# A change to a kernel

A Trainium2 kernel in Tile. Each change is traced through the code before it is run; then its result is given, and at the end why.

## The inputs

From the reference program:

~~~python
D_MODEL = 1024
BATCH = 1
SEQ = 256
DEPTH = 1
FOX_HEADS = 8
FOX_HEAD_DIM = 64
FOX_WIDTH = FOX_HEADS * FOX_HEAD_DIM
RET_HEADS = 4
RET_HEAD_DIM = 128
RET_WIDTH = RET_HEADS * RET_HEAD_DIM
MIX_WIDTH = FOX_WIDTH + RET_WIDTH
D_FF = 4 * D_MODEL
Q_BLOCK = 128
RET_CHUNK = 128
ROPE_BASE = 10000.0
EPS = 1e-6
N_MOD = 6
IN_COLS = 4 * FOX_WIDTH + FOX_HEADS + 4 * RET_WIDTH
DEPTH_2 = 2
NSA_HEADS = 8
NSA_KV_GROUPS = 2
NSA_HPG = NSA_HEADS // NSA_KV_GROUPS
NSA_HEAD_DIM = 64
NSA_WIDTH = NSA_HEADS * NSA_HEAD_DIM
NSA_KV_WIDTH = NSA_KV_GROUPS * NSA_HEAD_DIM
NSA_N_KV = 6
CMP_BLOCK = 32
CMP_STRIDE = 16
SEL_BLOCK = 64
SEL_TOP_N = 16
WINDOW = 512
NSA_QBLOCK = 64
POOL_WINDOWS = (2, 4, 8, 16)
POOL_GROUPS = len(POOL_WINDOWS)
POOL_WIDTH = D_MODEL - NSA_WIDTH
POOL_GROUP_DIM = POOL_WIDTH // POOL_GROUPS
A_IN = NSA_WIDTH + NSA_N_KV * NSA_KV_WIDTH + 3 * NSA_HEADS + POOL_WIDTH
GLA_HEADS = 4
GLA_KEY_WIDTH = D_MODEL // 2
GLA_VAL_WIDTH = D_MODEL
GLA_GATE_RANK = 16
def setup_inputs(seed=0):
    out = dict(first_inputs(seed))
    for name, value in second_inputs(seed + 1).items():
        if name != "x":
            out[name + "_2"] = value
    return out
def setup_inputs(seed=0):
    import zlib
    import numpy as np
    out = dict(_drawn_inputs(seed))
    spreads = {}
    factors = {'q_norm_gain': 8.0,
     'k_norm_gain': 8.0,
     'fox_out_gain': 8.0,
     'ret_out_gain': 7.239,
     'a_cmp_pos_2': 7.672,
     'a_cmp_b1_2': 54.69,
     'c_gate_b_2': 5.543}
    for name, (base, spread) in spreads.items():
        noise = np.random.default_rng([zlib.crc32(name.encode()), seed]).standard_normal(out[name].shape)
        drawn = base * np.exp(spread * noise) if base else spread * noise
        out[name] = __import__('jax').numpy.asarray(drawn.astype(out[name].dtype))
    for name, factor in factors.items():
        out[name] = (out[name] * factor).astype(out[name].dtype)
    return out
~~~

## The kernel

This version passes the check below. Parts that the changes do not touch are left out, as marked.

~~~python
# ... lines 1 to 4 stand in the diff
import concourse.tile as tile
from concourse import mybir
from concourse._compat import with_exitstack
F32 = mybir.dt.float32
F32R = mybir.dt.float32r
BF16 = mybir.dt.bfloat16
U8 = mybir.dt.uint8
AF = mybir.ActivationFunctionType
ALU = mybir.AluOpType
AX = mybir.AxisListType
PSUM = bass.MemoryType.PSUM
P = 128
D = 1024
KT = 8
ALPHA = 4 ** 0.25
EPS = 1e-6
# ... lines 21 to 38 stand in the diff
V_END = V_B1 + 2
@with_exitstack
def net(ctx: ExitStack, tc: tile.TileContext, a: dict, out: bass.AP):
    nc = tc.nc
    nc.scalar.preload_act_table_set("natural_log_exp_and_others")
    one = ctx.enter_context(tc.tile_pool(name="one", bufs=1))
    wp = ctx.enter_context(tc.tile_pool(name="wp", bufs=1))
    sp = ctx.enter_context(tc.tile_pool(name="sp", bufs=1))
    ps = ctx.enter_context(tc.tile_pool(name="ps", bufs=1, space=PSUM))
    uid = [0]
    def nm(s):
# ... lines 50 to 57 stand in the diff
        def close(self):
            self.guard.__exit__(None, None, None)
    def sm(n, s="sm", p=P):
        return sp.tile([P, 32], F32, tag="sm", bufs=24, name=nm(s))[:p, :n]
    def yt(s="y"):
        return sp.tile([P, 1024], F32, tag="y", bufs=2, name=nm(s))
    def natt(s="nat"):
        return sp.tile([P, 1024], F32, tag="nat", bufs=2, name=nm(s))
    def h32t():
        return sp.tile([P, 512], F32, tag="h32", bufs=2, name=nm("h32"))
    def xt(s="x"):
        return sp.tile([P, 1024], F32, tag="x", bufs=2, name=nm(s))
    def actT(s):
        return sp.tile([P, KT, 256], F32R, tag="actT", bufs=4, name=nm(s))
    def bank(tag):
        return lambda s="b": ps.tile([P, 512], F32, tag=tag, bufs=2, name=nm(s))
    bankA, bankO, bankL, bankT = (bank(t) for t in "AOLT")
    V, S, G, T = nc.vector, nc.scalar, nc.gpsimd, nc.tensor
    def tt(o, x, y, op, e=None):
        (e or V).tensor_tensor(o, x, y, op=op)
    def mm(o, l, r, start, stop):
        T.matmul(o, l, r, start=start, stop=stop)
    def mm3(o, lhs, rhs, start, stop):
        (lh, ll), (rh, rl) = lhs, rhs
        mm(o, lh, rl, start, False)
        mm(o, ll, rh, False, False)
        mm(o, lh, rh, False, stop)
    cst = one.tile([P, C_END], F32, name="cst")
    vec = one.tile([P, V_END], F32, name="vec")
    xs = [xt("x0"), xt("x1")]
    nc.sync.dma_start(vec, a["vec"])
    for t in range(2):
        nc.sync.dma_start(xs[t], a["x"][t * P:(t + 1) * P, :])
    nc.sync.dma_start(cst[:, :C_BTRI], a["cst"][:, :C_BTRI])
    ident = cst[:, C_ID:C_ID + P]
    tri = cst[:, C_TRI:C_TRI + P]
    ones = cst[:, C_ONE:C_ONE + P]
    identb = one.tile([P, P], BF16, name="identb")
    maskb = one.tile([P, P], BF16, name="maskb")
    glam = one.tile([P, P], U8, name="glam")
    def load(src, n):
# ... lines 99 to 106 stand in the diff
        return hi, lo
    def split(raw, n, e=None):
        hi, lo = wtile(n)
        S.copy(hi, raw)
        tt(lo, raw, hi.bitcast(F32), ALU.subtract, e)
        return hi, lo
    def rstd(v, n):
        y = sm(n, "rs")
        w = sm(n, "rw")
        S.activation(w, v, AF.Ln)
        S.activation(y, w, AF.Exp, scale=-0.5)
        if n == 1:
            V.tensor_scalar(w, y, y, v, op0=ALU.mult, op1=ALU.mult)
        else:
            tt(w, y, y, ALU.mult)
            tt(w, w, v, ALU.mult)
        V.tensor_scalar(w, w, -0.5, 1.5, op0=ALU.mult, op1=ALU.add)
        r = sm(n, "rr")
        tt(r, y, w, ALU.mult)
        return r
    def bc(v, n):
        return v.unsqueeze(2).to_broadcast([v.shape[0], v.shape[1], n])
    def g3(x, k):
        return x.rearrange("p (k n) -> p k n", k=k)
    def transposes(src, n=4):
        pt = bankT()
        for i in range(n):
            T.transpose(pt[:, i * P:(i + 1) * P], src[:, i * P:(i + 1) * P], ident)
        return pt
    def split_T(src, t, hi, lo, g=None, b=None, k0=0, nk=8):
        for h in range(nk // 4):
            pt = g3(transposes(src[:, h * 512:(h + 1) * 512]), 4)
            ks = slice(k0 + 4 * h, k0 + 4 * h + 4)
            ho, lo_ = hi[:, ks, t * P:(t + 1) * P], lo[:, ks, t * P:(t + 1) * P]
            if g is None:
                S.copy(ho, pt)
                tt(lo_, pt, ho.bitcast(F32), ALU.subtract)
                continue
            h32 = g3(h32t(), 4)
            tt(h32, pt, bc(g[:, ks], P), ALU.mult)
            if b is not None:
                tt(h32, h32, bc(b[:, ks], P), ALU.add)
            S.copy(ho, h32)
            tt(lo_, h32, ho.bitcast(F32), ALU.subtract)
    def pair(hi, lo, k, t):
        return hi[:, k, t * P:(t + 1) * P], lo[:, k, t * P:(t + 1) * P]
# ... lines 153 to 162 stand in the diff
    def proj_ts(h, us, t, bank=bankA):
        acc = bank("pj")
        for k in range(KT):
            mm3(acc[:, :us.ncol], pair(*h, k, t), us.get(k), k == 0, k == KT - 1)
        return acc
    def proj_ws(h, src, idx, bank=bankA):
        acc = bank("pw")
        for j in range(2):
            hi, lo = unit(src[idx + j, :, :1024], 1024)
            hi, lo = g3(hi, KT), g3(lo, KT)
            o = acc[:, j * 256:(j + 1) * 256]
            for k in range(KT):
                mm(o, hi[:, k], h[1][:, k], k == 0, False)
                mm(o, lo[:, k], h[0][:, k], False, False)
                mm(o, hi[:, k], h[0][:, k], False, k == KT - 1)
        return g3(acc, 2)
    cs = one.tile([P, 8], F32, name="cs")
    e8 = sm(8)
    S.activation(e8, vec[:, V_C:V_C + 8], AF.Exp, scale=-1.0)
    V.tensor_scalar(e8, e8, 1.0, None, op0=ALU.add)
# ... lines 183 to 193 stand in the diff
        S.activation(junk, x, AF.Square, accum_out=ss)
        v = sm(1)
        V.tensor_scalar(v, ss, 1.0 / D, EPS, op0=ALU.mult, op1=ALU.add)
        return rstd(v, 1)
    p0 = Scratch("p0")
    hA = (actT("hAh"), actT("hAl"))
# ... lines 200 to 202 left out
    ffp = bankT("ffp")
    def ada_load(kb):
        raws[kb] = [p0("ra0", 1024, 6) for _ in range(2)]
# ... lines 206 to 211 left out
    def weights(kb):
        e = G if kb < KT - 1 else V
        ws = wts[kb] = []
        for raw, n in zip(wraw.pop(kb), (1024, 512)):
            hi, lo = wtile(n)
            S.copy(hi, raw)
            for c in range(0, n, 512):
                cs_ = slice(c, c + 512)
# ... lines 220 to 229 left out
    def modulate(kb):
        accA = ada.pop(kb)
        pm = bankT("pm")
        for j in range(2):
            mm(pm[:, j:j + 1], accA[:, j * P:(j + 1) * P], ones[:, 0:1], True, True)
        for j in range(2):
            S.activation(modc[:, j * 8 + kb:j * 8 + kb + 1], pm[:, j:j + 1], AF.Identity,
                         bias=modb[:, j * 8 + kb:j * 8 + kb + 1])
# ... lines 238 to 244 left out
    def project(kb):
        cols = wts.pop(kb)
# ... lines 247 to 264 left out
    with tc.manual_schedule():
        rs = [rms_scale(xs[t], t) for t in range(2)]
        xn = [p0("xn", 1024, 2) for _ in range(2)]
# ... lines 268 to 281 left out
        for kb in range(KT):
# ... lines 283 to 292 left out
            if kb + 2 < KT:
                ada_fma(kb + 2)
            if kb + 1 < KT:
                low(kb + 1)
            if kb + 2 < KT:
                weights(kb + 2)
    nc.sync.dma_start(cst[:, C_BTRI:], a["cst"][:, C_BTRI:])
    G.tensor_copy(identb, ident)
    G.tensor_copy(maskb, cst[:, C_MASK:C_MASK + P])
    G.tensor_copy(glam, cst[:, C_GLA:C_GLA + P])
    p0.close()
# ... lines 304 to 310 stand in the diff
                V.tensor_scalar(acc, raw, c, None, op0=ALU.mult)
            else:
# ... lines 313 to 332 stand in the diff
    gq = one.tile([P, 1], F32, name="gq")
    V.tensor_scalar(gq[0:64], vec[0:64, V_GQ:V_GQ + 1], 0.125, None, op0=ALU.mult)
    V.tensor_scalar(gq[64:66], vec[64:66, V_GQ:V_GQ + 1], 1.0, None, op0=ALU.mult)
    logf, fqT, fkT, fv = {}, {}, {}, {}
    def fox_in(t):
        fft = p1("fft", P, 1, p=8)
        V.tensor_copy(fft, ffp[0:8, t * P:(t + 1) * P])
        res = p1("aug", 1056, 2).rearrange("p (j h n) -> p j h n", j=2, h=8)
        for j in range(2):
            V.memset(res[:, j, :, 64 + j], 1.0)
            S.copy(res[:, j, :, 0:64], g3(accs[t, j], 8))
        fv[t] = p1("fv", 512, 2)
# ... lines 345 to 351 left out
        S.activation(w, w, AF.Exp, scale=-1.0)
        S.activation(w, w, AF.Ln, bias=1.0)
        lf = one.tile([P, 8], F32, name=f"logf{t}")
        V.scalar_tensor_tensor(lf, z, 0.0, w, op0=ALU.min, op1=ALU.subtract)
        logf[t] = lf
        ss = sm(16)
# ... lines 358 to 375 left out
        for j, (d, g) in enumerate(((fqT, gq), (fkT, vec[:, V_GK:V_GK + 1]))):
            d[t] = p1("fT", 1024, 4)
            for h in range(2):
                pt = bankT("fpt")
# ... lines 380 to 385 left out
        S.activation(o, src, AF.Exp, scale=-1.0)
        S.activation(o, o, AF.Ln, bias=1.0)
        S.activation(o, o, AF.Exp, scale=-1.0)
        return o
    def fox_core(t):
        nk = t + 1
# ... lines 392 to 394 left out
        for b in range(8 // hb):
# ... lines 396 to 405 left out
            for i in range(hb):
                h = b * hb + i
                S.activation(g3(p, hb)[:, i], g3(lg, hb)[:, i], AF.Exp, bias=nmx[:, i:i + 1],
                             accum_out=rs[:, h:h + 1])
            pt = transposes(p)
# ... lines 411 to 422 left out
        ss = sm(8)
        V.tensor_reduce(ss, g3(sq, 8), axis=AX.X, op=ALU.add)
# ... lines 425 to 440 left out
    def ret_rope(t, j, acc):
# ... lines 442 to 450 left out
        pt = transposes(o)
        rT[t, j] = p1("rT", 512, 4)
        S.copy(rT[t, j], pt)
    def ret_core(t):
        sts = []
        sbs = p1("aug", 1056, 2)
        for m in range(t + 1):
            st = bankL("st")
            for h in range(4):
                hs = slice(h * P, (h + 1) * P)
# ... lines 461 to 465 left out
        for h in range(4):
            hs = slice(h * P, (h + 1) * P)
# ... lines 468 to 470 left out
    def head_rms(o, nh, inv, eps, sq, ro):
        S.activation(sq, o, AF.Square)
        ss = sm(nh)
        V.tensor_reduce(ss, g3(sq, nh), axis=AX.X, op=ALU.add)
        V.tensor_scalar(ss, ss, inv, eps, op0=ALU.mult, op1=ALU.add)
        r = rstd(ss, nh)
        tt(g3(ro, nh), g3(o, nh), bc(r, 512 // nh), ALU.mult)
        return ro
    def ret_out(t, ro, rg):
        s = sigmoid(rg, p1("sig", 512, 1))
        tt(s, s, rg, ALU.mult)
        tt(ro, ro, s, ALU.mult)
        split_T(ro, t, *mixed, g=gmix, k0=4, nk=4)
    for t in range(2):
        fox_in(t)
    grp = [Units(a["w_in_b"], 4 * i, 512, 2) for i in range(5)]
    for k in (0, 2):
# ... lines 488 to 494 stand in the diff
    fo[0] = fox_core(0)
    for j in range(2):
        for t in range(2):
            ret_rope(t, j, proj_ts(hA, grp[j], t))
    fo[1] = fox_core(1)
    for t in range(2):
        acc = proj_ts(hA, grp[2], t)
        rv[t] = p1("rv", 512, 2)
        S.copy(rv[t], acc)
    for t in range(2):
        ro[t] = ret_core(t)
    for t in range(2):
        fox_out(t, fo[t], proj_ts(hA, grp[3], t, bankL))
    for t in range(2):
# ... lines 509 to 520 stand in the diff
                self.n[t] += 1
                for c in range(2):
# ... lines 523 to 531 stand in the diff
            r = pm("relu", 512, 2)[:, :src.shape[1]]
# ... lines 533 to 550 stand in the diff
            r = relu2(u, acc.rearrange("p a n -> p (a n)"))
            uT[p] = (pm("uh", 512, 5, F32R), pm("ul", 512, 5, F32R))
            S.activation(uT[p][0], r, AF.Square)
# ... lines 554 to 618 stand in the diff
            x = natt()
# ... lines 620 to 667 stand in the diff
    cw2 = one.tile([64, P], F32, name="cw2")
    nc.sync.dma_start(cw2, a["cmp_w2"])
    acc = proj_ws(hC, a["a_in_ws"], 0)
    stk = p2("stk", 1024, 1).rearrange("p (k g n) -> p k g n", k=2, g=2)
    for g in range(2):
        src = acc[64 * g:64 * g + 64]
        S.copy(stk[0:64, :, g, :], src)
        V.tensor_copy(stk[64:128, :, g, 0:255], src[:, :, 1:256])
    acc = proj_ws(hC, a["a_in_ws"], 2)
    kTg = [p2("kTg", 512, 2) for _ in range(2)]
    for g in range(2):
        (S.copy if g == 0 else V.tensor_copy)(kTg[g][0:64], acc[64 * g:64 * g + 64].rearrange("p a n -> p (a n)"))
    qTn = [p2("qTn", 1024, 2) for _ in range(2)]
    for b in range(2):
        acc = proj_ws(hC, a["a_in_ws"], 4 + 2 * b)
        for t in range(2):
            for par in range(2):
                src = acc[64 * par:64 * par + 64, :, t * P:(t + 1) * P]
                dst = qTn[t][0:64].rearrange("p (h n) -> p h n", h=8)[:, 4 * b + par:4 * b + par + 3:2]
# ... lines 687 to 691 left out
    for j in range(2):
        for g in range(2):
            s0 = stk[:, j, g, :]
            src = bass.AP(s0.tensor, s0.offset, [s0.ap[0], [2, 16], [16, 15]])
# ... lines 696 to 706 left out
    V.tensor_scalar(hw, hw, 0.044715, 1.0, op0=ALU.mult, op1=ALU.add)
    tt(hw, hw, hx, ALU.mult)
    S.activation(hw, hw, AF.Exp, scale=-2.0 * math.sqrt(2.0 / math.pi))
    V.tensor_scalar(hw, hw, 1.0, None, op0=ALU.add)
# ... lines 711 to 720 left out
    def nsa_core(t):
        nk = t + 1
# ... lines 723 to 731 left out
        V.tensor_reduce(mx, w3, axis=AX.X, op=ALU.max)
# ... lines 733 to 736 left out
        V.tensor_reduce(fc, w3, axis=AX.X, op=ALU.add)
# ... lines 738 to 742 left out
        for b in range(2):
            pt = bankT("pct")
# ... lines 745 to 747 left out
        for g in range(2):
# ... lines 749 to 754 left out
            for i in range(0, 4, 2 // nk):
                hs = list(range(i, i + 2 // nk))
# ... lines 757 to 763 left out
                mm(md, identb, maskb[:, None, :].to_broadcast([P, 2 * len(hs), P]), False, True)
                nm_ = sm(4)
                nb = 2 * len(hs)
                V.tensor_reduce(nm_[:, :nb], g3(lg, nb), axis=AX.X, op=ALU.max, negate=True)
                p = p2("np", 512, 2)
                rs = sm(4)
                for q in range(nb):
                    S.activation(g3(p, nb)[:, q], g3(lg, nb)[:, q], AF.Exp, bias=nm_[:, q:q + 1],
                                 accum_out=rs[:, q:q + 1])
                f = sm(4)
                V.reciprocal(f[:, :nb], rs[:, :nb])
                h0 = 4 * g + i
                tt(f[:, :nb].rearrange("p (h b) -> p h b", b=2), f[:, :nb].rearrange("p (h b) -> p h b", b=2),
# ... lines 777 to 786 stand in the diff
                        (S.copy if (br + k) % 2 else V.tensor_copy)(dst, pt[:, :, br, k])
            for br in range(2):
                for k in range(nk):
                    for par in range(2):
                        rhs = g3(pTs[br][k], 4)[:, par:par + 3:2]
                        mm(oP[par], vkv[k][:, br * P + g * 64:br * P + g * 64 + 64], rhs, False, br == 1 and k == t)
            ho, lo = (m[:, 2 * g:2 * g + 2, t * P:(t + 1) * P] for m in mixB)
            src = g3(o[:, 0:256], 2)
# ... lines 795 to 802 stand in the diff
    pw = p2("pw", 512, 1)
    nc.sync.dma_start(pw, a["pool_w"])
    for g in range(4):
        gs = slice(g * P, (g + 1) * P)
        pr = bankA("pr")
        mm(pr[:, 0:P], un[0][:, gs], poA[:, g * 256:g * 256 + P], True, True)
        mm(pr[:, P:256], un[0][:, gs], poA[:, g * 256 + P:g * 256 + 256], True, False)
        mm(pr[:, P:256], un[1][:, gs], poB[:, gs], False, True)
        rT_ = p2("prT", 256, 2)
        V.tensor_copy(rT_, pr[:, :256])
        py = bankA("py")
        mm(py[:, :256], pw[:, gs], rT_, True, True)
        sc_ = vec[:, V_PSC + g:V_PSC + g + 1]
        S.activation(mixB[0][:, 4 + g], py[:, :256], AF.Identity, scale=sc_)
        V.scalar_tensor_tensor(mixB[1][:, 4 + g], py[:, :256], sc_, mixB[0][:, 4 + g].bitcast(F32),
                               op0=ALU.mult, op1=ALU.subtract)
    op = OutProj(a["a_out"], mixB)
# ... lines 820 to 848 stand in the diff
        z = bankO("gz")
        mm(z, aT, gw2[0:17], True, True)
        w = p3("loga", 512, 2)
        S.activation(w, z, AF.Abs)
        S.activation(w, w, AF.Exp, scale=-1.0)
        S.activation(w, w, AF.Ln, bias=1.0)
        V.scalar_tensor_tensor(w, z, 0.0, w, op0=ALU.min, op1=ALU.subtract)
        loga[t] = w
        pb = bankL("gb")
        for h in range(4):
            hs = slice(h * P, (h + 1) * P)
            mm(pb[:, hs], w[:, hs], cst[:, C_BTRI:C_BTRI + P], True, True)
        E[t], Ei[t] = p3("E", 512, 2), p3("Ei", 512, 2)
        S.activation(E[t], pb, AF.Exp)
        S.activation(Ei[t], pb, AF.Exp, scale=-1.0)
        bl_ = sm(4)
        V.tensor_copy(bl_, g3(pb, 4)[:, :, 63])
        kuE[t] = p3("kuE", 256, 2)
# ... lines 867 to 882 stand in the diff
    kT0 = p3("kT0", 512, 1)
    for b in range(2):
        acc = proj_ws(hE, a["c_in_k"], 2 * b)
        for t in range(2):
            src = acc[:, :, t * P:(t + 1) * P]
            hs = slice(2 * b, 2 * b + 2)
            tt(g3(ktT[t], 4)[:, hs], src, g3(Ei[t], 4)[:, hs], ALU.mult)
            tt(g3(kuT[t], 4)[:, hs], src[:, :, 0:64], g3(kuE[t], 4)[:, hs], ALU.mult)
        S.copy(g3(kT0, 4)[:, 2 * b:2 * b + 2], acc[:, :, 0:P])
    sf = bankL("sf")
    mm(sf, cst[:, C_SUF:C_SUF + P], loga[0], True, True)
    sfe = p3("sfe", 512, 1)
    S.activation(sfe, sf, AF.Exp)
    ks = p3("ks", 512, 1)
# ... lines 897 to 904 left out
    for b in range(2):
        acc = proj_ws(hE, a["c_in_q"], 2 * b)
        for t in range(2):
            hs = slice(2 * b, 2 * b + 2)
# ... lines 909 to 911 left out
    def gla_core(t):
        pa = bankL("att")
        po = bankT("off")
        for h in range(4):
            hs = slice(h * P, (h + 1) * P)
# ... lines 917 to 919 left out
        at = p3("at", 512, 2)
# ... lines 921 to 929 left out
        for b in range(2):
            o = bankO("go")
            for i in range(2):
                h = 2 * b + i
                os_ = slice(i * 256, (i + 1) * 256)
                mm(o[:, os_], at[:, h * P:(h + 1) * P], vt[t][:, h * 256:(h + 1) * 256], True, t == 0)
                if t == 1:
                    mm(o[:, os_], qx[:, h * P:(h + 1) * P], state[:, h * 256:(h + 1) * 256], False, True)
            res.append(head_rms(o, 2, 1.0 / 256, LN_EPS, p3("sq", 512, 2), p3("go", 512, 4)))
# ... lines 939 to 941 left out
    ru = [Units(a["c_in_r"], 4 * i, 512, 2) for i in range(2)]
    for b in range(2):
        for t in range(2):
            acc = proj_ts(hE, ru[b], t)
            s = sigmoid(acc, p3("gs", 512, 2))
            tt(s, s, acc, ALU.mult)
# ... lines 948 to 969 stand in the diff
    c = np.zeros((P, C_END), f)
    c[:, C_ID:C_ID + P] = np.eye(P)
    c[:, C_TRI:C_TRI + P] = j[:, None] <= j[None, :]
    c[:, C_ONE:C_ONE + P] = 1.0
    same = (j[:, None] // 64) == (j[None, :] // 64)
    c[:, C_BTRI:C_BTRI + P] = ((j[:, None] <= j[None, :]) & same) / 16.0
    c[:, C_SUF:C_SUF + P] = (j[:, None] > j[None, :]) / 16.0
    c[:, C_MASK:C_MASK + P] = np.where(j[:, None] >= j[None, :], 0.0, NEG)
    c[:, C_GLA:C_GLA + P] = (j[:, None] <= j[None, :]) & same
    end = np.arange(15) * 16 + 31
    for t in range(2):
        ok = end[None, :] <= (t * P + j)[:, None]
        c[:, C_CMPA + 16 * t:C_CMPA + 16 * t + 15] = np.where(ok, 0.0, NEG)
# ... lines 983 to 998 left out
def _arrays(i):
    f = np.float32
    A = np.ascontiguousarray
    i = {k: np.asarray(v) for k, v in i.items()}
    c, rope, dec, pool = _constants()
    def cols(v, n):
        return v.reshape(n, P).T
    def ts(w, nk):
        n = w.shape[1]
        return w.reshape(KT // nk, nk, P, n).transpose(0, 2, 1, 3).reshape(KT // nk, P, nk * n)
    def ws(w):
        n = w.shape[1] // P
        return w.reshape(KT, P, n, P).transpose(2, 1, 0, 3).reshape(n, P, 1024)
    def pad(us):
        m = max(u.shape[2] for u in us)
# ... lines 1014 to 1020 stand in the diff
    v[0:64, V_GQ] = i["q_norm_gain"][0]
# ... lines 1022 to 1029 stand in the diff
    v[0:64, V_B1:V_B1 + 2] = i["a_cmp_b1_2"][0].T
    wa = i["w_ada"][0]
    m = wa[:, :2048].reshape(2, 4, P, 2, KT, P).transpose(4, 0, 2, 1, 3, 5).reshape(KT, 2, P, 1024)
    rest = wa.reshape(KT, P, 6, 1024)[:, :, (2, 3, 4, 5)].transpose(2, 0, 1, 3)
    wi = i["w_in"][0]
    fq, fk, fv, fog = (wi[:, 512 * n:512 * n + 512] for n in range(4))
    ff = wi[:, 2048:2056]
    rq, rk, rv, rg = (wi[:, 2056 + 512 * n:2056 + 512 * n + 512] for n in range(4))
    aw = i["a_w_in_2"][0]
    kv = aw[:, 512:1280].reshape(1024, 6, P)
    gu = aw[:, 1280:]
    cw = i["c_w_in_2"][0]
# ... lines 1042 to 1048 stand in the diff
        "w_out": i["w_out"][0].reshape(KT, P, D),
        "ln_nat": np.stack(lns),
        "a_in_ts": pad([ts(np.concatenate([kv[:, 3], kv[:, 5]], 1), 4), ts(gu[:, :268], 4), ts(gu[:, 268:], 4)]),
        "a_in_ws": ws(np.concatenate([kv[:, 0], kv[:, 1], kv[:, 2], kv[:, 4], aw[:, :512]], 1)),
        "cmp_w1": i["a_cmp_w1_2"][0].reshape(2, 16, P, 64).transpose(0, 2, 1, 3).reshape(2, P, 1024),
        "cmp_w2": i["a_cmp_w2_2"][0].transpose(1, 0, 2).reshape(64, P),
        "pool_w": i["a_pool_w_2"][0].transpose(1, 0, 2).reshape(P, 512),
        "a_out": i["a_w_out_2"][0].reshape(KT, P, D),
        "gla_w2": np.concatenate([i["c_gate_w2_2"][0], i["c_gate_b_2"]], 0),
        "c_in_v0": ts(np.concatenate([cw[:, 3072:3088], cw[:, 1024:1280]], 1), 4),
        "c_in_v1": ts(cw[:, 1280:1792], 2),
        "c_in_v2": ts(cw[:, 1792:2048], 4),
        "c_in_k": ws(cw[:, 512:1024]), "c_in_q": ws(cw[:, 0:512]),
        "c_in_r": np.concatenate([ts(cw[:, 2048:2560], 2), ts(cw[:, 2560:3072], 2)], 0),
        "c_out": i["c_w_out_2"][0].reshape(KT, P, D),
    }
# ... lines 1065 to 1072 stand in the diff
    import concourse.bacc as _bacc
    from concourse.bass_utils import run_bass_kernel_spmd as _run
    nc = _bacc.Bacc("TRN2", target_bir_lowering=False, num_devices=1)
    arrays, aps = {}, {}
    for name, x in _arrays(inputs).items():
        arrays[f"in_{name}_dram"] = x
        aps[name] = nc.dram_tensor(f"in_{name}_dram", x.shape, F32, kind="ExternalInput").ap()
    out = nc.dram_tensor("out_0_dram", (256, D), F32, kind="ExternalOutput").ap()
# ... lines 1081 to 1083 left out
    return r.results[0]["out_0_dram"].reshape(1, 256, D)
~~~

## The check

Each version is built for the chip and then run in the instruction-level simulator with its race detector on. The run must end, and the outputs must be finite and agree with the reference within bounds. A version can fail by a data race, a semaphore race, a deadlock, NaN or inf, wrong values, a read of memory that it has not written, or a refusal by the build. The simulator fills memory that was never written with NaN and refuses most reads of bytes that still belong to an earlier tile. Tile gives a tile its slot at its first write; tiles of one tag take their slots in the order in which the code first writes them, while other ready work may be reordered; a deadlock over slots is found when the kernel is built.

## Change 1, to the kernel above

~~~diff
--- before.py
+++ after.py
@@ -1,4 +1,5 @@
 import math
+from functools import partial
 from contextlib import ExitStack
 import numpy as np
 import concourse.bass as bass
@@ -21,18 +22,19 @@
 LN_EPS = 1e-5
 NEG = -1e30
 UNIT = 1088
+NTS = 3
+ENGINES = {mybir.EngineType.PE, mybir.EngineType.DVE, mybir.EngineType.Activation, mybir.EngineType.Pool}
 C_ID, C_TRI, C_ONE, C_BTRI, C_SUF, C_MASK, C_GLA = (128 * i for i in range(7))
 C_CMPA = 896
 C_CMPM = C_CMPA + 32
 C_END = C_CMPM + 32
 V_C = 0
 V_BADA = V_C + 8
-V_GMIX = V_BADA + 48
+V_GMIX = V_BADA + 16
 V_GQ = V_GMIX + 8
 V_GK = V_GQ + 1
 V_BF = V_GK + 1
-V_LN = V_BF + 8
-V_PSC = V_LN + 64
+V_PSC = V_BF + 8
 V_NG = V_PSC + 4
 V_POS = V_NG + 8
 V_B1 = V_POS + 32
@@ -50,8 +52,8 @@
         uid[0] += 1
         return f"{s}_{uid[0]}"
     class Scratch:
-        def __init__(self, name):
-            self.guard = tc.tile_pool(name=name, bufs=1, reuse_waits="tile")
+        def __init__(self, name, side="left"):
+            self.guard = tc.tile_pool(name=name, bufs=1, side=side, reuse_waits="tile")
             self.pool = self.guard.__enter__()
         def __call__(self, tag, n, bufs, dt=F32, p=P):
             return self.pool.tile([P, n], dt, tag=tag, bufs=bufs, name=nm(tag))[:p]
@@ -99,8 +101,8 @@
         raw = wp.tile([P, UNIT], F32, tag="raw", bufs=3, name=nm("raw"))
         nc.sync.dma_start(raw[:, :n], src)
         return raw[:, :n]
-    def unit(src, n):
-        return split(load(src, n), n)
+    def unit(src, n, e=None):
+        return split(load(src, n), n, e)
     def wtile(n):
         hi = wp.tile([P, UNIT], F32R, tag="wh", bufs=6, name=nm("wh"))[:, :n]
         lo = wp.tile([P, UNIT], F32R, tag="wl", bufs=6, name=nm("wl"))[:, :n]
@@ -153,10 +155,10 @@
     class Units:
         def __init__(self, src, idx, ncol, nk):
             self.src, self.idx, self.ncol, self.nk, self.got = src, idx, ncol, nk, {}
-        def get(self, k):
+        def get(self, k, e=None):
             u = k // self.nk
             if u not in self.got:
-                hi, lo = unit(self.src[self.idx + u, :, :self.nk * self.ncol], self.nk * self.ncol)
+                hi, lo = unit(self.src[self.idx + u, :, :self.nk * self.ncol], self.nk * self.ncol, e)
                 self.got[u] = (g3(hi, self.nk), g3(lo, self.nk))
             hi, lo = self.got[u]
             return hi[:, k % self.nk], lo[:, k % self.nk]
@@ -183,11 +185,10 @@
     r8 = sm(8)
     V.reciprocal(r8, e8)
     tt(cs, vec[:, V_C:V_C + 8], r8, ALU.mult)
-    modb = one.tile([P, 32], F32, name="modb")
-    for i, j in enumerate((0, 1, 3, 4)):
-        V.tensor_scalar(modb[:, i * 8:(i + 1) * 8], vec[:, V_BADA + j * 8:V_BADA + j * 8 + 8],
-                        1.0 if j in (1, 4) else 0.0, None, op0=ALU.add)
-    modc = one.tile([P, 32], F32, name="modc")
+    modb = one.tile([P, 16], F32, name="modb")
+    for j in range(2):
+        V.tensor_scalar(modb[:, j * 8:j * 8 + 8], vec[:, V_BADA + j * 8:V_BADA + j * 8 + 8], float(j), None, op0=ALU.add)
+    modc = one.tile([P, 16], F32, name="modc")
     def rms_scale(x, t):
         junk = yt("sq")
         ss = sm(1)
@@ -304,7 +305,7 @@
     p1 = Scratch("p1")
     def ada_vec(i, acc):
         for k in range(KT):
-            raw = natt("rada")
+            raw = yt("rada")
             nc.sync.dma_start(raw, a["w_ada_r"][i, k])
             c = cs[:, k:k + 1]
             if k == 0:
@@ -313,20 +314,15 @@
                 V.tensor_scalar(raw, raw, c, None, op0=ALU.mult)
                 tt(acc, acc, raw, ALU.add, G)
             yield
-    def gate_bc(j, g):
+    def mod_bc(j, g, plus=0.0):
         for h in range(2):
             hs = slice(h * 512, (h + 1) * 512)
             row = h32t()[0:1]
-            nc.sync.dma_start(row, a["b_gate"][j:j + 1, hs])
+            nc.sync.dma_start(row, a["b_ada_r"][j:j + 1, hs])
             tt(g[0:1, hs], g[0:1, hs], row, ALU.add)
             pt = bankT("pg")
             mm(pt, ones, g[:, hs], True, True)
-            S.copy(g[:, hs], pt)
-    def mod_cols(j, acc):
-        pt = bankT("pm")
-        for k in range(KT):
-            mm(pt[:, k:k + 1], acc[:, k * P:(k + 1) * P], ones[:, 0:1], True, True)
-        tt(modc[:, j * 8:j * 8 + 8], pt[:, :8], modb[:, j * 8:j * 8 + 8], ALU.add)
+            S.activation(g[:, hs], pt, AF.Identity, bias=plus)
     def run(g):
         for _ in g:
             pass
@@ -488,7 +484,7 @@
         grp[0].get(k)
     gm = one.tile([P, 1024], F32, name="gm")
     run(ada_vec(0, gm))
-    sfa, cfa = yt("sfa"), yt("cfa")
+    sfa, cfa = natt("sfa"), natt("cfa")
     run(ada_vec(1, sfa))
     run(ada_vec(2, cfa))
     fo, ro = {}, {}
@@ -509,12 +505,16 @@
         ret_out(t, ro[t], proj_ts(hA, grp[4], t, bankL))
     class OutProj:
         def __init__(self, src, m):
-            self.src, self.m, self.us, self.acc, self.n = src, m, {}, {}, {}
+            self.src, self.m, self.us, self.acc, self.n, self.did = src, m, {}, {}, {}, {}
         def part(self, t, ks):
             if t not in self.acc:
                 self.acc[t] = [(bankA, bankO)[t]("wo") for _ in range(2)]
                 self.n[t] = 0
+                self.did[t] = set()
             for k in ks:
+                if k in self.did[t]:
+                    continue
+                self.did[t].add(k)
                 if k not in self.us:
                     self.us[k] = unit(self.src[k], 1024)
                 hi, lo = self.us[k]
@@ -523,9 +523,58 @@
                     cs_ = slice(c * 512, (c + 1) * 512)
                     mm3(self.acc[t][c], pair(*self.m, k, t), (hi[:, cs_], lo[:, cs_]), self.n[t] == 1, self.n[t] == KT)
             return self.acc[t]
-    def mlp(w1a, w1b, w2, h, done, side=None):
-        NTS = 2
-        LATE = 3
+    HALF = [slice(0, 512), slice(512, 1024)]
+    def half_T(src, t, c, h):
+        pt = g3(transposes(src[:, HALF[c]]), 4)
+        yield
+        ho, lo = (x[:, 4 * c:4 * c + 4, t * P:(t + 1) * P] for x in h)
+        S.copy(ho, pt)
+        tt(lo, pt, ho.bitcast(F32), ALU.subtract)
+    def norm_T(t, src, r, first, last, h):
+        first(0)
+        rr = r()
+        last(0, rr)
+        yield
+        p0_, p1_ = half_T(src, t, 0, h), half_T(src, t, 1, h)
+        next(p0_)
+        first(1)
+        last(1, rr)
+        yield
+        next(p1_)
+        run(p0_)
+        yield
+        run(p1_)
+    def handover(acc0, steps, chain_, units, todo):
+        V_, G_ = V, G
+        with tc.manual_schedule(engines=ENGINES):
+            g = chain_(0, acc0)
+            next(g)
+            steps[0]()
+            units[0](G_)
+            steps[1]()
+            next(g)
+            units[1](G_)
+            steps[2]()
+            steps[3]()
+            next(g)
+            steps[4]()
+            next(g)
+            units[2](V_)
+            acc1 = steps[5]()
+            units[3](G_)
+            run(g)
+            g = chain_(1, acc1)
+            next(g)
+            units[4](G_)
+            todo[0]()
+            next(g)
+            units[5](G_)
+            for f in todo[1:-1]:
+                f()
+            next(g)
+            todo[-1]()
+            run(g)
+    def mlp(op, ks, chain_, w1a, w1b, w2, h, done, side=None):
         uT = {}
         pm = Scratch(nm("pm"))
         def relu2(o, src):
@@ -533,18 +582,28 @@
             S.activation(r, src, AF.Relu)
             tt(o, r, r, ALU.mult)
             return r
-        for t in range(2):
-            for p in range(NTS):
-                if t == 0:
-                    uT[p] = (pm("uh", 512, 5, F32R), pm("ul", 512, 5, F32R))
-                    uT[p, "w"] = Units(w1a, 2 * p, 256, 4)
-                acc = proj_ts(h, uT[p, "w"], t, bankL)
-                r = pm("ur", 256, 2)
-                relu2(r, acc[:, :256])
-                pt = g3(transposes(r, 2)[:, :256], 2)
-                ho, lo = (g3(x, 2)[:, :, t * P:(t + 1) * P] for x in uT[p])
-                S.copy(ho, pt)
-                tt(lo, pt, ho.bitcast(F32), ALU.subtract)
+        ua = [Units(w1a, 2 * p, 256, 4) for p in range(NTS)]
+        ur = {}
+        def ts_pair(t, p):
+            acc = proj_ts(h, ua[p], t, bankL)
+            ur[t, p] = pm("ur", 256, 4)
+            relu2(ur[t, p], acc[:, :256])
+        def ts_T(t, p):
+            if t == 0:
+                uT[p] = (pm("uh", 512, 5, F32R), pm("ul", 512, 5, F32R))
+            pt = g3(transposes(ur[t, p], 2)[:, :256], 2)
+            ho, lo = (g3(x, 2)[:, :, t * P:(t + 1) * P] for x in uT[p])
+            S.copy(ho, pt)
+            tt(lo, pt, ho.bitcast(F32), ALU.subtract)
+        acc0 = op.part(0, ks)
+        handover(acc0, [partial(op.part, 1, (k,)) for k in ks], chain_,
+                 [partial(ua[i // 2].get, 4 * (i % 2)) for i in range(6)],
+                 [partial(ts_pair, 0, p) for p in range(NTS)])
+        for p in range(NTS):
+            ts_T(0, p)
+            ts_pair(1, p)
+        for p in range(NTS):
+            ts_T(1, p)
         def m1(p):
             acc = proj_ws(h, w1b, 2 * (p - NTS), bankL)
             u = pm("u", 512, 2)
@@ -554,65 +613,74 @@
             tt(uT[p][1], u, uT[p][0].bitcast(F32), ALU.subtract)
         ws = {}
         acc = {}
-        def m2(p, t):
-            for j in range(2):
-                f = 2 * p + j
-                if f not in ws:
-                    ws[f] = unit(w2[f], 1024)
-                hi, lo = ws[f]
-                sl = slice(j * 256 + t * P, j * 256 + (t + 1) * P)
-                for c in range(2):
-                    if (t, c) not in acc:
-                        acc[t, c] = (bankA, bankO)[t]("m2")
-                    cs_ = slice(c * 512, (c + 1) * 512)
-                    mm3(acc[t, c], (uT[p][0][:, sl], uT[p][1][:, sl]), (hi[:, cs_], lo[:, cs_]), f == 0, f == 31)
+        def m2(f, t):
+            p, j = divmod(f, 2)
+            if f not in ws:
+                ws[f] = unit(w2[f], 1024)
+            hi, lo = ws[f]
+            sl = slice(j * 256 + t * P, j * 256 + (t + 1) * P)
+            for c in range(2):
+                if (t, c) not in acc:
+                    acc[t, c] = (bankA, bankO)[t]("m2")
+                mm3(acc[t, c], (uT[p][0][:, sl], uT[p][1][:, sl]), (hi[:, HALF[c]], lo[:, HALF[c]]), f == 0, f == 31)
+            return acc[t, 0], acc[t, 1]
         for p in range(16):
             if p + 2 < 16 and p + 2 >= NTS:
                 m1(p + 2)
-            if p < 16 - LATE:
+            if p < 13:
                 for t in range(2):
-                    m2(p, t)
+                    m2(2 * p, t)
+                    m2(2 * p + 1, t)
             if side is not None:
                 next(side, None)
-        for t in range(2):
-            for p in range(16 - LATE, 16):
-                m2(p, t)
-            done(t, (acc[t, 0], acc[t, 1]))
+        for f in range(26, 32):
+            acc0 = m2(f, 0)
+        steps = [partial(m2, f, 1) for f in range(26, 32)]
+        done(acc0, steps)
         pm.close()
     hB = (actT("hBh"), actT("hBl"))
-    def add_gated(dst, x, banks, g):
-        for c in range(2):
-            cs_ = slice(c * 512, (c + 1) * 512)
-            w = h32t()
-            tt(w, banks[c], g[:, cs_], ALU.mult)
-            tt(dst[:, cs_], w, x[:, cs_], ALU.add)
+    def add_gated(x, banks, g, c):
+        w = h32t()
+        tt(w, banks[c], g[:, HALF[c]], ALU.mult)
+        tt(x[:, HALF[c]], w, x[:, HALF[c]], ALU.add)
     op = OutProj(a["w_out"], mixed)
     for t in range(2):
         op.part(t, (0, 1))
-    gate_bc(0, gm)
-    for t in range(2):
-        add_gated(xs[t], xs[t], op.part(t, range(2, 8)), gm)
-        if t == 0:
-            mod_cols(2, sfa)
-            mod_cols(3, cfa)
-            p1.close()
-        r = rms_scale(xs[t], t)
-        xn = yt("xn")
-        V.tensor_scalar(xn, xs[t], r, None, op0=ALU.mult)
-        split_T(xn, t, *hB, g=modc[:, 24:32], b=modc[:, 16:24])
+    mod_bc(0, gm)
+    mod_bc(1, sfa)
+    mod_bc(2, cfa, 1.0)
+    def chain_m1(t, banks):
+        x, y, ss, v = xs[t], yt("y1"), sm(2), sm(1)
+        for c in range(2):
+            add_gated(x, banks, gm, c)
+            S.activation(y[:, HALF[c]], x[:, HALF[c]], AF.Square, accum_out=ss[:, c:c + 1])
+        V.tensor_scalar(v, ss[:, 0:1], ss[:, 1:2], 1.0 / D, op0=ALU.add, op1=ALU.mult)
+        V.tensor_scalar(v, v, EPS, None, op0=ALU.add)
+        yield
+        def first(c):
+            tt(y[:, HALF[c]], x[:, HALF[c]], cfa[:, HALF[c]], ALU.mult)
+        def last(c, r):
+            V.scalar_tensor_tensor(y[:, HALF[c]], y[:, HALF[c]], r, sfa[:, HALF[c]], op0=ALU.mult, op1=ALU.add)
+        yield from norm_T(t, y, lambda: rstd(v, 1), first, last, hB)
+    p1.close()
     pgf = Scratch("pgf")
     gf = pgf("gf", 1024, 1)
     hC = (actT("hCh"), actT("hCl"))
     def gate_f():
         yield from ada_vec(3, gf)
-        gate_bc(1, gf)
-    def done1(t, banks):
-        add_gated(xs[t], xs[t], banks, gf)
-        split_T(xs[t], t, *hC)
-    mlp(a["m1a"], a["m1b"], a["m1o"], hB, done1, gate_f())
-    pgf.close()
-    def lnv(i):
-        return vec[:, V_LN + i * 8:V_LN + i * 8 + 8]
+        mod_bc(3, gf)
+    def chain_m1o(t, banks):
+        for c in range(2):
+            add_gated(xs[t], banks, gf, c)
+        yield
+        yield
+        p0_, p1_ = half_T(xs[t], t, 0, hC), half_T(xs[t], t, 1, hC)
+        next(p0_)
+        yield
+        next(p1_)
+        run(p0_)
+        yield
+        run(p1_)
     def ln_bc(i):
         r = []
         for j in range(2):
@@ -620,48 +688,59 @@
             nc.sync.dma_start(x, a["ln_nat"][i + j].unsqueeze(0).to_broadcast([P, 1024]))
             r.append(x)
         return r
-    def add_res(y, x, banks, alpha):
-        for c in range(2):
-            cs_ = slice(c * 512, (c + 1) * 512)
-            V.scalar_tensor_tensor(y[:, cs_], x[:, cs_], alpha, banks[c], op0=ALU.mult, op1=ALU.add)
-    def layer_norm(banks, x, alpha=ALPHA):
-        y = yt()
-        st = sm(12)
-        add_res(y, x, banks, alpha)
-        for c in range(2):
-            cs_ = slice(c * 512, (c + 1) * 512)
-            V.bn_stats(st[:, c * 6:c * 6 + 6], y[:, cs_])
-        mv = sm(2)
-        V.bn_aggr(mv, g3(st, 2))
-        v = sm(1)
-        V.tensor_scalar(v, mv[:, 1:2], LN_EPS, None, op0=ALU.add)
-        r = rstd(v, 1)
-        V.tensor_scalar(y, y, mv[:, 0:1], r, op0=ALU.subtract, op1=ALU.mult)
-        return y
-    def ln_step(t, banks, x, i, nat, h, x_new, alpha=ALPHA):
-        z = layer_norm(banks, x, alpha)
-        split_T(z, t, *h, g=lnv(i), b=lnv(i + 1))
-        tt(x_new, z, nat[0], ALU.mult, G)
-        tt(x_new, x_new, nat[1], ALU.add, G)
+    def ln_chain(i, h=None, done=None):
+        nat = ln_bc(i)
+        def run_(t, banks):
+            x, y, st, mv, v = xs[t], yt(), sm(12), sm(2), sm(1)
+            for c in range(2):
+                V.scalar_tensor_tensor(y[:, HALF[c]], x[:, HALF[c]], ALPHA, banks[c], op0=ALU.mult, op1=ALU.add)
+                V.bn_stats(st[:, c * 6:c * 6 + 6], y[:, HALF[c]])
+            V.bn_aggr(mv, g3(st, 2))
+            V.tensor_scalar(v, mv[:, 1:2], LN_EPS, None, op0=ALU.add)
+            yield
+            def first(c):
+                V.scalar_tensor_tensor(y[:, HALF[c]], y[:, HALF[c]], mv[:, 0:1], nat[0][:, HALF[c]],
+                                       op0=ALU.subtract, op1=ALU.mult)
+            def last(c, r):
+                V.scalar_tensor_tensor(x[:, HALF[c]], y[:, HALF[c]], r, nat[1][:, HALF[c]], op0=ALU.mult, op1=ALU.add)
+                if done is not None:
+                    done(t, c, x)
+            if h is not None:
+                yield from norm_T(t, x, lambda: rstd(v, 1), first, last, h)
+                return
+            first(0)
+            first(1)
+            r = rstd(v, 1)
+            last(0, r)
+            last(1, r)
+        return run_
     nsu = [Units(a["a_in_ts"], 2 * i, n, 4) for i, n in ((0, 256), (1, 268), (2, 268))]
-    mixB = (actT("nmh"), actT("nml"))
-    p2 = Scratch("p2")
-    vkv = [p2("vkv", 256, 2) for _ in range(2)]
-    un = [p2("un", 512, 2) for _ in range(2)]
     gat = [one.tile([P, 24], F32, name=f"gat{t}") for t in range(2)]
+    vkv, un = {}, {}
     def nsa_v(t):
+        vkv[t] = q2("vkv", 256, 2)
         S.copy(vkv[t], proj_ts(hC, nsu[0], t)[:, :256])
     def nsa_u0(t):
         acc = proj_ts(hC, nsu[1], t)
+        un[t] = q2("un", 512, 2)
         S.activation(gat[t], acc[:, :24], AF.Exp, scale=-1.0)
+        S.copy(un[t][:, 0:244], acc[:, 24:268])
+    def nsa_u1(t):
+        S.copy(un[t][:, 244:512], proj_ts(hC, nsu[2], t)[:, :268])
+    nsa_in = (nsa_v, nsa_u0, nsa_u1)
+    def m1_done(acc0, steps):
+        handover(acc0, steps, chain_m1o, [partial(nsu[i // 2].get, 4 * (i % 2)) for i in range(6)],
+                 [partial(f, 0) for f in nsa_in])
+    q2 = Scratch("q2", "right")
+    mlp(op, range(2, 8), chain_m1, a["m1a"], a["m1b"], a["m1o"], hB, m1_done, gate_f())
+    pgf.close()
+    p2 = Scratch("p2")
+    mixB = (actT("nmh"), actT("nml"))
+    for f in nsa_in:
+        f(1)
+    for t in range(2):
         V.tensor_scalar(gat[t], gat[t], 1.0, None, op0=ALU.add)
         V.reciprocal(gat[t], gat[t])
-        V.tensor_copy(un[t][:, 0:244], acc[:, 24:268])
-    def nsa_u1(t):
-        V.tensor_copy(un[t][:, 244:512], proj_ts(hC, nsu[2], t)[:, :268])
-    for t in range(2):
-        nsa_v(t)
-        nsa_u0(t)
     cmpw = [p2("cw1", 1024, 2) for _ in range(2)]
     for j in range(2):
         nc.sync.dma_start(cmpw[j], a["cmp_w1"][j])
@@ -777,10 +856,6 @@
                    gv[:, h0:h0 + len(hs), 1:3], ALU.mult)
                 tt(g3(p, nb), g3(p, nb), bc(f[:, :nb], 512 // nb), ALU.mult)
                 pt = transposes(p).rearrange("p (h b k n) -> p h b k n", h=len(hs), b=2, k=nk)
-                for n, hh in enumerate(hs):
-                    for br in range(2):
-                        for k in range(nk):
-                            pass
                 for br in range(2):
                     for k in range(nk):
                         dst = g3(pTs[br][k], 4)[:, i:i + len(hs)]
@@ -795,8 +870,6 @@
             S.copy(ho, src)
             tt(lo, src, ho.bitcast(F32), ALU.subtract)
     nsa_core(0)
-    for t in range(2):
-        nsa_u1(t)
     poA, poB = p2("cw1", 1024, 2), p2("poB", 512, 1)
     nc.sync.dma_start(poA, a["poolc"][:, 0:1024])
     nc.sync.dma_start(poB, a["poolc"][:, 1024:1536])
@@ -820,29 +893,33 @@
     op.part(0, range(4, 8))
     nsa_core(1)
     hD = (actT("hDh"), actT("hDl"))
-    op.part(1, range(4, 8))
-    nat = ln_bc(0)
-    for t in range(2):
-        ln_step(t, op.part(t, range(0, 4)), xs[t], 0, nat, hD, xs[t])
-        if t == 0:
-            p2.close()
+    op.part(1, (4, 5))
+    p2.close()
+    q2.close()
     hE = (actT("hEh"), actT("hEl"))
-    nat2 = ln_bc(2)
-    mlp(a["m2a"], a["m2b"], a["m2o"], hD, lambda t, b: ln_step(t, b, xs[t], 2, nat2, hE, xs[t]))
+    gv_u = [Units(a["c_in_v0"], 0, 272, 4), Units(a["c_in_v1"], 0, 512, 2), Units(a["c_in_v2"], 0, 256, 4)]
+    q3 = Scratch("q3", "right")
+    vt, av = {}, {}
+    def gla_v(i, t):
+        c0, n, o = ((0, 256, 16), (256, 512, 0), (768, 256, 0))[i]
+        acc = proj_ts(hE, gv_u[i], t)
+        if i == 0:
+            vt[t] = q3("vt", 1024, 2)
+            av[t] = sm(16)
+            S.copy(av[t], acc[:, 0:16])
+        S.copy(vt[t][:, c0:c0 + n], acc[:, o:o + n])
+    def m2_done(acc0, steps):
+        handover(acc0, steps, ln_chain(2, hE), [partial(gv_u[0].get, 4 * i) for i in range(2)] +
+                 [partial(gv_u[1].get, 2 * i) for i in range(4)], [partial(gla_v, i, 0) for i in range(2)])
+    mlp(op, (6, 7, 0, 1, 2, 3), ln_chain(0, hD), a["m2a"], a["m2b"], a["m2o"], hD, m2_done)
     p3 = Scratch("p3")
     gw2 = p3("gw2", 512, 1)
     nc.sync.dma_start(gw2[0:17], a["gla_w2"])
     mixC = (actT("gmh"), actT("gml"))
-    gv_u = [Units(a["c_in_v0"], 0, 272, 4), Units(a["c_in_v1"], 0, 512, 2), Units(a["c_in_v2"], 0, 256, 4)]
-    vt = [p3("vt", 1024, 2) for _ in range(2)]
     loga, E, Ei, kuE, bl = {}, {}, {}, {}, {}
     def gla_a(t):
-        acc = proj_ts(hE, gv_u[0], t)
-        av = sm(16)
-        V.tensor_copy(av, acc[:, 0:16])
-        S.copy(vt[t][:, 0:256], acc[:, 16:272])
         pt = bankT("pa")
-        T.transpose(pt[0:16, 0:P], av, ident)
+        T.transpose(pt[0:16, 0:P], av[t], ident)
         aT = p3("aT", P, 2, p=17)
         G.memset(aT, 1.0)
         V.tensor_copy(aT[0:16], pt[0:16, 0:P])
@@ -867,16 +944,12 @@
         for h in range(4):
             S.activation(kuE[t][:, h * 64:h * 64 + 64], pb[:, h * P:h * P + 64], AF.Exp, scale=-1.0,
                          bias=bl_[:, h:h + 1])
-    def gla_v(t, i):
-        c0, n = ((256, 512), (768, 256))[i - 1]
-        acc = proj_ts(hE, gv_u[i], t)
-        (S.copy if i == 1 else V.tensor_copy)(vt[t][:, c0:c0 + n], acc[:, :n])
     gla_a(0)
     gla_v(0, 1)
+    gla_v(1, 1)
     gla_a(1)
-    gla_v(1, 1)
     for t in range(2):
-        gla_v(t, 2)
+        gla_v(2, t)
     ktT = [p3("ktT", 512, 2) for _ in range(2)]
     kuT = [p3("kuT", 256, 2) for _ in range(2)]
     qtT = [p3("qtT", 512, 2) for _ in range(2)]
@@ -948,22 +1021,20 @@
             tt(s, s, go[t][b], ALU.mult)
             split_T(s, t, *mixC, g=vec[:, V_NG:V_NG + 8], k0=4 * b, nk=4)
     hF = (actT("hFh"), actT("hFl"))
-    p3.close()
     op = OutProj(a["c_out"], mixC)
     for t in range(2):
         op.part(t, range(0, 2))
-    nat = ln_bc(4)
-    for t in range(2):
-        ln_step(t, op.part(t, range(2, 8)), xs[t], 4, nat, hF, xs[t])
-    natF = ln_bc(6)
-    def final(t, banks):
-        z = layer_norm(banks, xs[t])
-        for c in range(2):
-            cs_ = slice(c * 512, (c + 1) * 512)
-            tt(z[:, cs_], z[:, cs_], natF[0][:, cs_], ALU.mult)
-            tt(z[:, cs_], z[:, cs_], natF[1][:, cs_], ALU.add)
-            nc.sync.dma_start(out[t * P:(t + 1) * P, cs_], z[:, cs_])
-    mlp(a["m3a"], a["m3b"], a["m3o"], hF, final)
+    p3.close()
+    q3.close()
+    def store(t, c, x):
+        nc.sync.dma_start(out[t * P:(t + 1) * P, HALF[c]], x[:, HALF[c]])
+    def m3_done(acc0, steps):
+        ch = ln_chain(6, done=store)
+        run(ch(0, acc0))
+        for f in steps:
+            acc1 = f()
+        run(ch(1, acc1))
+    mlp(op, range(2, 8), ln_chain(4, hF), a["m3a"], a["m3b"], a["m3o"], hF, m3_done)
 def _constants():
     f = np.float32
     j = np.arange(P)
@@ -1014,7 +1085,7 @@
         return np.concatenate([np.pad(u, ((0, 0), (0, 0), (0, m - u.shape[2]))) for u in us], 0)
     v = np.zeros((P, V_END), f)
     v[:, V_C:V_C + 8] = cols(i["c"][0], 8)
-    v[:, V_BADA:V_BADA + 48] = cols(i["b_ada"][0], 48)
+    v[:, V_BADA:V_BADA + 16] = cols(i["b_ada"][0][:2048], 16)
     v[:, V_GMIX:V_GMIX + 4] = cols(i["fox_out_gain"][0].reshape(-1), 4)
     v[:, V_GMIX + 4:V_GMIX + 8] = cols(i["ret_out_gain"][0].reshape(-1), 4)
     v[:, V_GQ:V_GQ + 2] = 1.0
@@ -1022,8 +1093,6 @@
     v[0:64, V_GK] = i["k_norm_gain"][0]
     v[:, V_BF:V_BF + 8] = i["b_forget"][0][None]
     lns = [i[n][l] for l in range(2) for n in ("ln1_g_2", "ln1_b_2", "ln2_g_2", "ln2_b_2")]
-    for n, x in enumerate(lns):
-        v[:, V_LN + 8 * n:V_LN + 8 * n + 8] = cols(x, 8)
     v[:, V_PSC:V_PSC + 4] = cols(i["a_pool_scale_2"][0], 4)
     v[:, V_NG:V_NG + 8] = np.tile(cols(i["c_norm_g_2"][0], 2), (1, 4))
     v[:, V_POS:V_POS + 32] = i["a_cmp_pos_2"][0].reshape(2, 16, P).transpose(2, 0, 1).reshape(P, 32)
@@ -1042,7 +1111,7 @@
     r = {
         "x": i["x"][0], "vec": v, "cst": c, "rope": rope, "dec": dec, "poolc": pool,
         "w_ada_m": m, "w_ada_r": rest,
-        "b_gate": i["b_ada"][0].reshape(6, 1024)[[2, 5]],
+        "b_ada_r": i["b_ada"][0].reshape(6, 1024)[2:],
         "w_in_a": np.concatenate([fq, fk, fv], 1).reshape(KT, P, 1536),
         "w_ff": ff.reshape(KT, P, 8).transpose(1, 0, 2).reshape(P, 64),
         "w_in_b": np.concatenate([ts(w, 2) for w in (rq, rk, rv, fog, rg)], 0),
@@ -1065,8 +1134,9 @@
     for n, (w1, w2) in enumerate(((i["w_mlp_in"][0], i["w_mlp_out"][0]),
                                   (i["mlp_w1_2"][0], i["mlp_w2_2"][0]),
                                   (i["mlp_w1_2"][1], i["mlp_w2_2"][1]))):
-        r[f"m{n + 1}a"] = np.concatenate([ts(w1[:, 256 * p:256 * p + 256], 4) for p in range(2)], 0)
-        r[f"m{n + 1}b"] = ws(w1[:, 512:])
+        c = 256 * NTS
+        r[f"m{n + 1}a"] = np.concatenate([ts(w1[:, p:p + 256], 4) for p in range(0, c, 256)], 0)
+        r[f"m{n + 1}b"] = ws(w1[:, c:])
         r[f"m{n + 1}o"] = w2.reshape(32, P, D)
     return {k: A(x.astype(f, copy=False)) for k, x in r.items()}
 def kernel(**inputs):
~~~

### Trace

1. Hunks in order.
- `partial`, `NTS=3` and `ENGINES` are added. The `vec` layout shrinks: V_BADA takes 16 columns and V_LN is gone.
- `Scratch` gets `side`; `unit` and `Units.get` get `e`.
- `modb` and `modc` go to 16 columns. `ada_vec` raw moves to tag y; `sfa` and `cfa` move to tag nat.
- `gate_bc` becomes `mod_bc`; `mod_cols` goes.
- `OutProj` gets `did`. New are `half_T`, `norm_T` and `handover`, the last under `manual_schedule(engines=ENGINES)`.
- `mlp` is rewritten (tags uh, ul, ur 4; banks L, A, O). `chain_m1`, `chain_m1o` and `ln_chain` replace `ln_step` and `final`.
- `vkv` and `un` move to right-side pool q2; `vt` to q3; `av` becomes a kept sm tile.
- The host arrays `b_ada_r`, `m{n}a` and `m{n}b` change.

2. Names and host layout. `w_ada_r` holds chunks (2,3,4,5) and `b_ada_r` is `reshape(6, 1024)[2:]`, so row j matches chunk j+2. `mod_bc(0,gm)` is the gate, `mod_bc(1,sfa)` the shift, `mod_bc(2,cfa,1.0)` the scale plus one, and `mod_bc(3,gf)` the second gate. `modb` needs only j=0 (+0) and j=1 (+1), as before, filled from 16 `cols`. `V_LN` has no printed reader left. `m1a` has 3 pieces of 2 units, and `Units(w1a, 2*p, 256, 4)` reads 0..5. `m1b` has (4096-768)/128 = 26 units, and `m1(15)` reads 2*12 = 24 and 25. All indices close.

3. Is the new arithmetic equal? `chain_m1`: y = x*cfa, then y*r + sfa, with r from (ss0+ss1)/D + EPS. That is the modulated rms norm. y first serves as the Square output and is then overwritten by `first`. `ln_chain`: y = ALPHA*x + bank; (y-mean)*gain; times r plus bias into x. The old result was ((y-mean)*r)*gain + bias, algebraically the same, and the transposed copy now comes from the same x. Half 0 of x is overwritten only after both halves of y were formed before the first yield. Values hold.

4. Do the generators survive the number of `next` calls? In `handover`, chain 0 gets four `next` calls, then `run`. `chain_m1` yields once and `norm_T` three times: four, so none raises StopIteration. `chain_m1o` has four yields as well: two after the adds, one after `next(p0_)`, one after `run(p0_)`. Chain 1 gets three, then `run`. `ln_chain(6, done=store)` has one yield and is only run whole. Closed.

5. Slots of wh/wl, 6 each, in the first handover. `op.part(0, range(2,8))` fills six with k=2..7. Step 0 is `op.part(1,(2,))`, the last reader of unit 2, and only then does `units[0]` take a slot. Step 1 precedes `units[1]`. Steps 2, 3 and 4 precede `units[2]`; step 5 precedes `units[3]`. The last two find k=6 and 7 released. Is a written order circular across engines? `S.copy(hi, raw)` of `units[0]` waits on step 0's matmuls, which stand earlier on TensorE and need nothing from that copy. At the end the six slots hold `ua[0..2]`; `ts_pair(1,p)` reads them before `m1(3)` needs a slot. No cycle.

6. Second handover: `op.part(0, range(4,8))` holds 4 units; `op.part(1,(4,5))` finishes two. Then `ks=(6,7,0,1,2,3)`: `did[0]` skips 6 and 7, and 0..3 are loaded, so six are live. n[0] reaches 4+4 = 8 = KT. For t=1, n is 2 after (4,5) and six steps make 8. Start and stop each fall once. The third has (0,1) then 2..7, also 8.

7. End of an mlp: f=26..31 for t=0 holds six `ws` units, released one by one by `m2(f,1)`. The new units are six in each case (nsu 3*2; gv_u 2+4). `todo[0]` reads units 0 and 1. With three todo entries, the middle one uses 2,3 and the last 4,5, after `units[5]`. With gv_u, the last reads units 2..5, also after it. `gla_v(i,t)` calls match the new argument order; `gla_v(0,1)` writes `av[1]` before `gla_a(1)` transposes it.

8. PSUM. `acc0` holds both A banks and t=1 both O banks. The chain reads A in its first part, and `todo` takes A only after `run(g)` of chain 0. Chain 1 reads O, which no `todo` asks for. `ts_pair` takes L. `norm_T` has two T tiles live at most: pt0 and pt1, the first read out by `run(p0_)`. The next T allocation is chain 1's, after `run(p1_)`. The Trainium skill raises an error for two engines in one bank and quadrant; every such pair here is two accesses of one tile, or successive holders of one slot, which Tile orders.

9. Tag nat, 2 slots: sfa and cfa last until chain 1 of `chain_m1`. `ln_bc(0)` comes next, and its tiles are last read by `last(1,·)` of its second chain; `ln_bc(2)` stands in `m2_done`, far later. Tag y: ada raws alternate with Square output and chain y; nothing holds both slots any more. `ur` with 4: three from t=0, a fourth from `ts_pair(1,0)`, and the next follows `ts_T(0,0)`. uh/ul with 5: at most four or so live (0..3). `side` finishes 8 yields and `mod_bc(3,gf)` within 16 trips, before `gf` is read.

10. Tag actT, 4 slots: hB takes hA's, hC takes mixed's, mixB takes hB's, hD takes hC's, hE takes mixB's, mixC takes hD's, hF takes hE's. For hD, the last hC readers (`nsa_u1(1)`, `proj_ws`) stand before. For hE, op's reads of mixB finished in the previous handover. `todo` for t=0 reads only columns 0..127 of the new h, all written by chain 0. Closed.

11. Pools. `p1.close()` comes before the mlp; `mixed` is in sp, so out projection reads survive. q2 (6 KiB) opens on the right and outlives pm and pgf on the left. p2 and p3 each lose exactly what q2 and q3 gain. pm is 20+4+4+4 = 32 KiB beside about 64 KiB each for wp and sp, well below 208. The builder's handling of `side` and `engines=` is not printed.

12. Operands. GpSimd subtracts raw and hi, both SBUF, so no PSUM reaches it. The VectorE ops with a bank have one PSUM tensor and one SBUF tensor. Activation bias 1.0 has the form used for Ln. The store reads x after `last` writes that half.

13. Weighing. No printed access lacks a writer or an order. The riskiest place is the fixed order in `handover` against six wh/wl slots; it is closed by each `steps[i]()` standing before the `units[i]` that takes its slot, and by `did` keeping six units live. The forecast is a pass, with residual doubt on the scheduler's options.

Verdict before the run: it passes the check (chance of passing: 82 in 100).

### Result

The version passed the check.

## Why change 1 passed

A near version deadlocked:

~~~text
DeadlockException: Deadlock detected!
Tile wh_1328_6857 (needed by I-6859, InstTensorCopy from kernel.py::112) is waiting for a slot of tag 'wh' of pool 'wp' (bufs=6); all of that tag's slots are held by wh_1279_6636, wh_1285_6658, wh_1290_6696, wh_1293_6708, wh_1300_6726, wh_1309_6771.
Tile raw_1358_7039 (needed by I-7040, InstDMACopy from kernel.py::102) is waiting for a slot of tag 'raw' of pool 'wp' (bufs=3); all of that tag's slots are held by raw_1327_6855, raw_1330_6873, raw_1355_7009.
Tile nat_1806_9526 (needed by I-9527, InstDMACopy from kernel.py::684) is waiting for a slot of tag 'nat' of pool 'sp' (bufs=2); all of that tag's slots are held by nat_1476_7649, nat_1477_7651.
[cut]
~~~

From that version to this one:

~~~diff
--- before.py
+++ after.py
@@ -506,10 +506,14 @@
     class OutProj:
         def __init__(self, src, m):
-            self.src, self.m, self.us, self.acc, self.n = src, m, {}, {}, {}
+            self.src, self.m, self.us, self.acc, self.n, self.did = src, m, {}, {}, {}, {}
         def part(self, t, ks):
             if t not in self.acc:
                 self.acc[t] = [(bankA, bankO)[t]("wo") for _ in range(2)]
                 self.n[t] = 0
+                self.did[t] = set()
             for k in ks:
+                if k in self.did[t]:
+                    continue
+                self.did[t].add(k)
                 if k not in self.us:
                     self.us[k] = unit(self.src[k], 1024)
@@ -942,9 +946,9 @@
                          bias=bl_[:, h:h + 1])
     gla_a(0)
-    gla_v(2, 0)
     gla_v(0, 1)
+    gla_v(1, 1)
     gla_a(1)
-    for i in (1, 2):
-        gla_v(i, 1)
+    for t in range(2):
+        gla_v(2, t)
     ktT = [p3("ktT", 512, 2) for _ in range(2)]
     kuT = [p3("kuT", 256, 2) for _ in range(2)]
~~~

The easiest place to break is the `wh`/`wl` budget after `m2_done`. Its handover loads both units of `gv_u[0]` and all four of `gv_u[1]`, filling the six slots of each tag, while only the t = 0 readers have run. `gv_u[2]` needs two more. Here `gla_v(0, 1)` comes first, the last reader of `gv_u[0]`, and frees two; `gla_v(1, 1)` frees four more. Only then does `gla_v(2, t)` load.

The near version wrote `gla_v(2, 0)` before `gla_v(0, 1)`. The message fits: six `wh` tiles are held, `wh_1328_6857` waits, and `raw_1327_6855` and `raw_1330_6873` are numbered like the two back-to-back loads of one `proj_ts`. They are likely `gv_u[2]`'s; the message names no call. Both calls take their accumulator from `bankA`, whose tag is first written in code order. So the t = 1 matmuls that would free a slot stand behind an accumulator that needs the missing unit. That rule is the stated Tile rule. The `nat` wait is likely downstream.

`did` guards something else. Without it `part(0, ...)` adds k = 6 and 7 twice and `n[0]` ends at 10, not `KT` = 8: not run, because the build stopped first.

The trace in hindsight. Steps 5 to 7 decided the forecast by counting slots in the handovers. Step 13 is false where it credits "`did` keeping six units live": `self.us` already caches k = 6 and 7, so six units are live either way; `did` keeps `n[0]` at 8 instead of 10. Step 7 is right that six `gv_u` units are filled and that `gla_v(0,1)` precedes `gla_a(1)`, but it never counts the two units of `gv_u[2]`, the place where the near version stuck. Step 10's place for `mixed`, and step 11's claim that it is in sp, rest on left-out lines. Step 11 also left `side` and `engines=` open; the pass settles that the build accepts both and that the pools fit. It does not settle chip behaviour.

To carry over. When a change preloads weight units up to a tag's full slot count, check that the last readers of enough of them are written before the next load of that tag, above all when both calls share an accumulator tag.
